# A change to a kernel

A Trainium2 kernel in Tile for eight cores. Each change is traced through the code before it is run; then its result is given, and at the end why.

## The inputs

From the reference program:

~~~python
D_MODEL = 1024
BATCH = 1
SEQ = 256
DEPTH = 1
CHUNK = 64
HEAD_DIM = 64
FOX_HEADS = 8
HGRN_HEADS = 8
FOX_WIDTH = FOX_HEADS * HEAD_DIM
HGRN_WIDTH = HGRN_HEADS * HEAD_DIM
N_BRANCHES = 2
Q_BLOCK = 128
N_EXPERTS = 16
N_GROUPS = 4
EXPERTS_PER_GROUP = N_EXPERTS // N_GROUPS
TOP_K = 2
D_EXPERT = D_MODEL
MOE_BLOCK = 512
LN_EPS = 1e-5
RMS_EPS = 1e-6
MASK_VALUE = -1e30
ALPHA = (2 * DEPTH) ** 0.25
BETA = (8 * DEPTH) ** -0.25
IN_SIZES = (FOX_WIDTH, FOX_WIDTH, FOX_WIDTH, FOX_HEADS, HGRN_WIDTH, HGRN_WIDTH, HGRN_WIDTH, HGRN_WIDTH, N_BRANCHES * D_MODEL)
N_IN = sum(IN_SIZES)
VALUE_SLOTS = (2, 6)
FOX_F_SLOT = 3
kernel_name = 'hybrid_fox_hgrn2_grouped_moe_deepnorm'
_drawn_inputs = setup_float32
def setup_float32(seed: int = 0) -> dict:
    key = jax.random.key(0)
    ks = jax.random.split(key, 24)
    nrm = jax.random.normal
    f32 = jnp.float32
    col_scale = jnp.concatenate([jnp.full((s,), BETA if i in VALUE_SLOTS else 1.0, f32) for i, s in enumerate(IN_SIZES)])
    fox_f_off = sum(IN_SIZES[:FOX_F_SLOT])
    b_in = 0.02 * nrm(ks[4], (DEPTH, N_IN), f32)
    b_in = b_in.at[:, fox_f_off:fox_f_off + FOX_HEADS].add(jnp.linspace(1.0, 4.0, FOX_HEADS))
    return {
        'x': nrm(ks[0], (BATCH, SEQ, D_MODEL), f32),
        'ln_in_g': 1.0 + 0.02 * nrm(ks[1], (D_MODEL,), f32),
        'ln_in_b': 0.02 * nrm(ks[2], (D_MODEL,), f32),
        'w_in': nrm(ks[3], (DEPTH, D_MODEL, N_IN), f32) * D_MODEL ** -0.5 * col_scale,
        'b_in': b_in,
        'w_fox_branch': nrm(ks[5], (DEPTH, FOX_WIDTH, D_MODEL), f32) * FOX_WIDTH ** -0.5 * BETA,
        'hgrn_lb_logits': 0.1 * nrm(ks[6], (DEPTH, HGRN_WIDTH), f32),
        'hgrn_norm_g': 1.0 + 0.02 * nrm(ks[7], (DEPTH, HGRN_WIDTH), f32),
        'w_hgrn_branch': nrm(ks[8], (DEPTH, HGRN_WIDTH, D_MODEL), f32) * HGRN_WIDTH ** -0.5 * BETA,
        'w_mix_out': nrm(ks[9], (DEPTH, D_MODEL, D_MODEL), f32) * D_MODEL ** -0.5 * BETA,
        'b_mix_out': 0.02 * nrm(ks[10], (DEPTH, D_MODEL), f32),
        'ln1_g': 1.0 + 0.02 * nrm(ks[11], (DEPTH, D_MODEL), f32),
        'ln1_b': 0.02 * nrm(ks[12], (DEPTH, D_MODEL), f32),
        'router_w': nrm(ks[13], (D_MODEL, N_EXPERTS), f32) * D_MODEL ** -0.5,
        'router_b': 0.01 * nrm(ks[14], (N_EXPERTS,), f32),
        'expert_w1': nrm(ks[15], (DEPTH, N_EXPERTS, D_MODEL, D_EXPERT), f32) * D_MODEL ** -0.5,
        'expert_w3': nrm(ks[16], (DEPTH, N_EXPERTS, D_MODEL, D_EXPERT), f32) * D_MODEL ** -0.5 * BETA,
        'expert_w2': nrm(ks[17], (DEPTH, N_EXPERTS, D_EXPERT, D_MODEL), f32) * D_EXPERT ** -0.5 * BETA,
        'ln2_g': 1.0 + 0.02 * nrm(ks[18], (DEPTH, D_MODEL), f32),
        'ln2_b': 0.02 * nrm(ks[19], (DEPTH, D_MODEL), f32),
    }
def setup_float32(seed=0):
    import zlib
    import numpy as np
    out = dict(_drawn_inputs(seed))
    spreads = {}
    factors = {'hgrn_norm_g': 22.971,
     'ln2_g': 24.3,
     'ln2_b': 23.848,
     'b_mix_out': 2.724,
     'router_b': 2.692}
    for name, (base, spread) in spreads.items():
        noise = np.random.default_rng([zlib.crc32(name.encode()), seed]).standard_normal(out[name].shape)
        drawn = base * np.exp(spread * noise) if base else spread * noise
        out[name] = __import__('jax').numpy.asarray(drawn.astype(out[name].dtype))
    for name, factor in factors.items():
        out[name] = (out[name] * factor).astype(out[name].dtype)
    return out
def setup_inputs():
    return {k: jnp.asarray(v).astype(jnp.bfloat16) for k, v in setup_float32(0).items()}
~~~

## The kernel

This version passes the check below. Parts that the changes do not touch are left out, as marked.

~~~python
import ml_dtypes
import numpy as np
import concourse.bass as bass
from concourse import mybir
F32 = mybir.dt.float32
BF = mybir.dt.bfloat16
AF = mybir.ActivationFunctionType
OP = mybir.AluOpType
AX = mybir.AxisListType
GROUPS = [list(range(8))]
ALPHA = 2.0 ** 0.25
# ... lines 12 to 17 stand in the diff
    return {
        "w_fox_branch": (None, None, ALL8),
        "w_hgrn_branch": (None, None, ALL8),
        "hgrn_norm_g": (None, ALL8),
        "w_mix_out": (None, ALL8, None),
        "expert_w1": (None, ALL8, None, None),
        "expert_w3": (None, ALL8, None, None),
        "expert_w2": (None, ALL8, None, None),
    }
def _consts():
    i = np.arange(128)
    r, c = i[:, None], i[None, :]
    cols = {}
    cols["U"] = (r <= c)
    levels = []
    masks = []
    for j in range(7):
        m = 64 >> j
        ref = (i // (2 * m)) * 2 * m + m - 1
        right = i > ref
        M = np.zeros((128, 128))
        for t in range(128):
            if right[t]:
                M[ref[t] + 1 : t + 1, t] = 1
            else:
                M[t + 1 : ref[t] + 1, t] = 1
        levels.append(M)
        tr = i[right]
        masks.append(((r // (2 * m)) == (tr[None, :] // (2 * m))) & (~right[:, None]))
    seq = [
        ("U", r <= c),
        ("L4", levels[4]), ("L5", levels[5]), ("L6", levels[6]),
        ("M70", r > c),
        ("L0", levels[0]), ("L1", levels[1]), ("L2", levels[2]), ("L3", levels[3]),
        ("LM", np.concatenate(masks, 1)),
        ("SU", r < c),
        ("MASK", np.where(c > r, -1e30, 0.0)),
        ("B64", ((r // 64) == (c // 64)) / 64.0),
        ("TOK", ((r % 32) == (c % 32)) / 4.0),
        ("SEL", np.concatenate([((r % 16) == (np.arange(32)[None, :] - 16 * t)) for t in range(2)], 1)),
        ("IOTA", np.broadcast_to(np.arange(64)[None, :], (128, 64))),
    ]
    off, arrs, o = {}, [], 0
    for n, a in seq:
        off[n] = o
        arrs.append(np.asarray(a, dtype=np.float64))
        o += a.shape[1]
    C = np.concatenate(arrs, 1).astype(ml_dtypes.bfloat16)
    ident = np.concatenate([np.eye(128), (np.arange(128)[:, None] == np.arange(128)[None, :] // 32)], 1).astype(ml_dtypes.bfloat16)
    own = np.zeros((8, 128, 2, 32))
    for s in range(8):
        for t in range(2):
            for p in range(16):
                own[s, 16 * s + p, t, 16 * t + p] = 1
    return off, C, ident, own.reshape(8, 128, 64).astype(ml_dtypes.bfloat16)
def kernel(tc, ins, outs):
    nc = tc.nc
    out = outs[0]
    PS = bass.MemoryType.PSUM
    off, Cn, identn, ownn = _consts()
    c_dram = nc.inline_tensor(Cn, name="kconst")
    i_dram = nc.inline_tensor(identn, name="kident")
    o_dram = nc.inline_tensor(ownn, name="kown")
    NC = Cn.shape[1]
    V, S, T, G = nc.vector, nc.scalar, nc.tensor, nc.gpsimd
    with tc.tile_pool(name="sb", bufs=1) as sb, tc.tile_pool(name="ps", bufs=8, space=PS) as psp:
        def bank(name, dt=F32):
            return psp.tile([128, 512 if dt == F32 else 1024], dt, name=name, tag="b")
        spid = nc.sync.partition_id()
        vpid = nc.vector.partition_id()
        S.preload_act_table_set(LNEXP)
        x = ins["x"]
        xs = sb.tile([128, 2, 1024], BF, name="xs")
        nc.sync.dma_start(out=xs[:, 0, :], in_=x[0, 0:128, :])
        nc.scalar.dma_start(out=xs[:, 1, :], in_=x[0, 128:256, :])
        ident = sb.tile([128, 256], BF, name="ident")
        nc.scalar.dma_start(out=ident[:], in_=i_dram[:, :])
        lnrow = sb.tile([16, 128], BF, name="lnrow")
        G.dma_start(out=lnrow[0:8, :], in_=ins["ln_in_g"].rearrange("(a b) -> a b", b=128))
        G.dma_start(out=lnrow[8:16, :], in_=ins["ln_in_b"].rearrange("(a b) -> a b", b=128))
        vrow = sb.tile([4, 7, 256], BF, name="vrow")
        VN = ("ln_in_g", "ln_in_b", "b_mix_out", "ln1_g", "ln1_b", "ln2_g", "ln2_b")
        for i_, n in enumerate(VN):
            v = ins[n]
            v = (v if len(v.shape) == 1 else v[0]).rearrange("(q c) -> q c", q=4)
            G.dma_start(out=vrow[:, i_, :], in_=v)
        w_in = ins["w_in"]
        W = sb.tile([128, 8, 706], BF, name="W")
        bro = sb.tile([1, 706], BF, name="bro")
        b_in = ins["b_in"]
        V.memset(W[:, :, 193:194], 0.0)
        V.memset(bro[:, 193:194], 0.0)
        SEGS = ((2056, 2, 512, 64, 194), (1536, 1, 0, 1, 192), (1544, 2, 1536, 64, 322), (0, 3, 512, 64, 0), (3592, 2, 1024, 128, 450))
        def wload(base, nseg, step, n, dst):
            wv = w_in[0].rearrange("(k p) n -> p k n", p=128)
            for s in range(nseg):
                nc.sync.dma_start(
                    out=W[:, :, dst + s * n : dst + (s + 1) * n],
                    in_=wv[:, :, bass.ds(spid * n + (base + s * step), n)],
                )
        def bload(base, nseg, step, n, dst):
            for s in range(nseg):
                nc.sync.dma_start(
                    out=bro[:, dst + s * n : dst + (s + 1) * n],
                    in_=b_in[:, bass.ds(spid * n + (base + s * step), n)],
                )
        for a in SEGS[:4]:
            wload(*a)
        for a in SEGS[:4]:
            bload(*a)
        cst = sb.tile([128, NC], BF, name="cst")
        nc.sync.dma_start(out=cst[:], in_=c_dram[:, :])
        ngrow = sb.tile([1, 64], BF, name="ngrow")
        nc.sync.dma_start(out=ngrow[:], in_=ins["hgrn_norm_g"][:, :])
        wload(*SEGS[4])
        bload(*SEGS[4])
        own = sb.tile([128, 64], BF, name="own")
        nc.sync.dma_start(out=own[:], in_=o_dram[bass.ds(spid, 1), :, :].rearrange("o p f -> (o p) f"))
        WB = sb.tile([128, 8, 128], BF, name="WB")
        nc.sync.dma_start(out=WB[0:64], in_=ins["w_fox_branch"][0].rearrange("(r c) n -> c r n", c=64))
        nc.sync.dma_start(out=WB[64:128], in_=ins["w_hgrn_branch"][0].rearrange("(r c) n -> c r n", c=64))
        WM = sb.tile([128, 1024], BF, name="WM")
        nc.sync.dma_start(out=WM[:], in_=ins["w_mix_out"][0])
        RW = sb.tile([128, 8, 16], BF, name="RW")
        nc.sync.dma_start(out=RW[:], in_=ins["router_w"].rearrange("(k p) e -> p k e", p=128))
        rbrow = sb.tile([1, 16], BF, name="rbrow")
        nc.sync.dma_start(out=rbrow[:], in_=ins["router_b"].rearrange("(o e) -> o e", o=1))
        EW = {}
        chunks = []
        for nm, e in (("expert_w1", 0), ("expert_w3", 0), ("expert_w1", 1), ("expert_w3", 1), ("expert_w2", 0), ("expert_w2", 1)):
            tl = sb.tile([128, 8, 1024], BF, name=f"{nm}_{e}")
            src = ins[nm][0, e].rearrange("(k p) n -> p k n", p=128)
            for k in range(0, 8, 2):
                chunks.append(nc.sync.dma_start(out=tl[:, k : k + 2, :], in_=src[:, k : k + 2, :]))
# ... lines 152 to 166 stand in the diff
        V.memset(ones[:], 1.0)
        eps_ln = sb.tile([128, 1], F32, name="eps_ln")
        V.memset(eps_ln[:], LN_EPS)
        eps_rms = sb.tile([128, 1], F32, name="eps_rms")
        V.memset(eps_rms[:], RMS_EPS)
        one_c = sb.tile([128, 1], F32, name="one_c")
        V.memset(one_c[:], 1.0)
        tokc = sb.tile([128, 128], F32, name="tokc")
        V.tensor_copy(tokc[:], cc("TOK"))
# ... lines 176 to 183 stand in the diff
                V.bn_stats(out=st[:, j, :], in_=xs[:, t, 512 * j : 512 * j + 512])
            mv = sb.tile([128, 2], F32, name=f"mv{t}")
            V.bn_aggr(out=mv[:], in_=st[:].rearrange("p a b -> p (a b)"))
# ... lines 187 to 282 stand in the diff
                sl = slot(h, j)
                hp = slice(64 * h, 64 * h + 64)
                T.matmul(
                    PT[h][:, 64 * j : 64 * j + 64].rearrange("p (n m) -> p n m", m=m),
                    KD[hp, sl, :], right(QD[hp, sl, :], m), start=True, stop=True,
# ... lines 288 to 301 stand in the diff
            T.matmul(o, vH[:, h, :], AD[:, h, :], start=True, stop=False)
            if h == 1:
                T.matmul(o, vH[:, 0, :], AD[:, 2, :], start=False, stop=False)
            for j in range(7):
                m = 64 >> j
                T.matmul(
# ... lines 308 to 313 stand in the diff
        T.matmul(msp[:, 0:128], cc("B64"), sq[:], start=True, stop=True)
# ... lines 315 to 364 stand in the diff
                (r,) = c.sems
                tot = 0
                for d, s_ in zip(dst, src):
                    tot += c.remote_dma_broadcast_einops(d, s_, remote_sem=r, repeat=pat)
                c.wait_inc(r, tot, acquire=[d for d in dst])
        def alltoall(dst, src, pat):
            with tc.collective(replica_groups=GROUPS, shared_outs=[dst], sems=1) as c:
                (r,) = c.sems
                tot = c.remote_dma_broadcast_einops(dst, src, remote_sem=r, rearrange=pat)
                c.wait_inc(r, tot, acquire=[dst])
        allgather([oall[:]], [snd[:]], "R p f -> S p R f")
        gp = bank("gp")
        for gi in range(2):
            o = gp[:, 256 * gi : 256 * gi + 256]
            for k in range(8):
                T.matmul(o, W[:, k, 450 + 128 * gi : 578 + 128 * gi], xT[:, k, :], start=(k == 0), stop=False)
            T.matmul(o, bro[:, 450 + 128 * gi : 578 + 128 * gi], ones256[:], start=False, stop=True)
        gt = sb.tile([128, 512], F32, name="gt", tag="s_gt")
        V.tensor_scalar(gt[:], gp[:], -40.0, None, OP.max)
# ... lines 384 to 389 stand in the diff
                T.matmul(rp[32 * q : 32 * q + 32, 0:256], own[:, 32 * t : 32 * t + 32], xh[:, t, 256 * q : 256 * q + 256], start=(t == 0), stop=(t == 1))
        res = sb.tile([128, 256], F32, name="res")
        V.tensor_tensor(res[:], rp[:, 0:256], vecs["ln_in_g"], OP.mult)
        V.tensor_tensor(res[:], res[:], vecs["ln_in_b"], OP.add)
        V.scalar_tensor_tensor(res[:], res[:], ALPHA, vecs["b_mix_out"], OP.mult, OP.add)
        yF, yH = bank("yF"), bank("yH")
        for r in range(8):
            T.matmul(yF[:, 0:256], WB[0:64, r, :], oall[0:64, r, :], start=(r == 0), stop=(r == 7))
            T.matmul(yH[:, 0:256], WB[64:128, r, :], oall[64:128, r, :], start=(r == 0), stop=(r == 7))
        m1 = sb.tile([128, 256], F32, name="m1")
        m2 = sb.tile([128, 256], F32, name="m2")
        mx = sb.tile([128, 256], BF, name="mx")
        V.tensor_tensor(m1[:], yF[:, 0:256], gt[:, 0:256], OP.mult)
        V.tensor_tensor(m2[:], yH[:, 0:256], gt[:, 256:512], OP.mult)
        V.tensor_tensor(mx[:], m1[:], m2[:], OP.add)
        zs = sb.tile([128, 2, 1024], BF, name="zs")
        def evac(dst, src, i):
            if i % 2 == 0:
                V.tensor_copy(dst, src)
            else:
                S.activation(out=dst, in_=src, func=AF.Copy)
        for t in range(2):
            for n in range(2):
                zp = bank(f"zp{t}{n}")
                T.matmul(zp[:], mx[:, 128 * t : 128 * t + 128], WM[:, 512 * n : 512 * n + 512], start=True, stop=True)
                evac(zs[:, t, 512 * n : 512 * n + 512], zp[:], n)
        zr1 = sb.tile([128, 2, 1024], BF, name="zr1")
        alltoall(zr1[:].rearrange("p t f -> p (t f)"), zs[:].rearrange("p t f -> p (t f)"), "R (S p) f -> S (R p) f")
        def reduce_rows(src, name):
            p = bank(name)
            for q in range(4):
                for t in range(2):
                    T.matmul(p[32 * q : 32 * q + 32, 0:256], cst[:, off["SEL"] + 32 * t : off["SEL"] + 32 * t + 32], src[:, t, 256 * q : 256 * q + 256], start=(t == 0), stop=(t == 1))
            return p
        def layer_norm_rows(z, g, b, name):
            st = sb.tile([128, 6], F32, name=name + "_st")
            V.bn_stats(out=st[:], in_=z[:])
            mv = sb.tile([128, 2], F32, name=name + "_mv")
            V.bn_aggr(out=mv[:], in_=st[:])
            V.scalar_tensor_tensor(mv[:, 1:2], mv[:, 0:1], mv[:, 0:1], mv[:, 1:2], OP.mult, OP.add)
            sp = bank(name + "_sp")
            T.matmul(sp[:, 0:2], tokc[:], mv[:], start=True, stop=True)
            mt = sb.tile([128, 2], F32, name=name + "_mt")
            V.tensor_copy(mt[:], sp[:, 0:2])
            rv = sb.tile([128, 1], F32, name=name + "_rv")
            V.scalar_tensor_tensor(rv[:], mt[:, 0:1], mt[:, 0:1], mt[:, 1:2], OP.mult, OP.subtract)
            S.activation(out=rv[:], in_=rv[:], func=AF.Ln, bias=eps_ln[:], scale=-1.0)
            S.activation(out=rv[:], in_=rv[:], func=AF.Exp, scale=-0.5)
            u = sb.tile([128, 256], F32, name=name + "_u")
            V.scalar_tensor_tensor(u[:], z[:], mt[:, 0:1], g[:], OP.subtract, OP.mult)
            o = sb.tile([128, 256], BF, name=name + "_o")
            V.scalar_tensor_tensor(o[:], u[:], rv[:, 0:1], b, OP.mult, OP.add)
            return o
        z1p = reduce_rows(zr1, "z1p")
        z1 = sb.tile([128, 256], F32, name="z1")
        V.tensor_tensor(z1[:], z1p[:, 0:256], res[:], OP.add)
        x1 = layer_norm_rows(z1, vecs["ln1_g"], vecs["ln1_b"], "l1")
        XW = 1040
        X = sb.tile([32, XW], BF, name="X")
        for q in range(4):
            src, dst = x1[32 * q : 32 * q + 32, :], X[:, 256 * q : 256 * q + 256]
            if q % 2 == 0:
                G.tensor_copy(dst, src)
            else:
                S.activation(out=dst, in_=src, func=AF.Copy)
        xtp = bank("xtp", BF)
        for j in range(2):
            T.transpose(xtp[:, 128 * j : 128 * j + 128], x1[:, 128 * j : 128 * j + 128], ident[:, 0:128])
        x1T = sb.tile([128, 2, 128], BF, name="x1T")
        V.tensor_copy(x1T[:], xtp[:, 0:256].rearrange("p (j t) -> p j t", j=2))
        lgp = bank("lgp")
        for q in range(4):
            for j in range(2):
                T.matmul(lgp[0:32, 0:16], x1T[:, j, 32 * q : 32 * q + 32], RW[:, 2 * q + j, :], start=(q == 0 and j == 0), stop=False)
        T.matmul(lgp[0:32, 0:16], ones[0:1, 0:32], rbrow[:], start=False, stop=True)
        lg = sb.tile([32, 4, 4], F32, name="lg")
        V.tensor_copy(lg[:], lgp[0:32, 0:16].rearrange("p (g e) -> p g e", g=4))
        gm = sb.tile([32, 4], F32, name="gm")
        V.tensor_reduce(gm[:], lg[:], AX.X, OP.max)
        m1x = sb.tile([32, 1], F32, name="m1x")
        V.tensor_reduce(m1x[:], gm[:], AX.X, OP.max)
        V.tensor_scalar(gm[:], gm[:], m1x[:, 0:1], -1e30, OP.is_lt, OP.mult)
        V.tensor_tensor(lg[:], lg[:], gm[:].unsqueeze(2).broadcast_to([32, 4, 4]), OP.add)
# ... lines 473 to 475 left out
        V.tensor_scalar(nm1[:], m1x[:], -1.0, None, OP.mult)
        ew = sb.tile([32, 16], F32, name="ew")
        S.activation(out=ew[:], in_=lg[:].rearrange("p g e -> p (g e)"), func=AF.Exp, bias=nm1[:], scale=1.0)
        den = sb.tile([32, 1], F32, name="den")
        V.scalar_tensor_tensor(ew[:], lg[:].rearrange("p g e -> p (g e)"), t8[:, 1:2], ew[:], OP.is_ge, OP.mult, accum_out=den[:])
        V.reciprocal(den[:], den[:])
        V.tensor_scalar(X[:, 1024:1040], ew[:], den[:, 0:1], None, OP.mult)
        XA = sb.tile([128, 2, XW], BF, name="XA")
        allgather([XA[:, 0, :], XA[:, 1, :]], [X[0:16, :], X[16:32, :]], "R p f -> S (R p) f")
# ... lines 485 to 488 left out
        rkp = bank("rkp")
        T.matmul(rkp[:, 0:4], cc("SU"), mk[:].rearrange("p t e -> p (t e)"), start=True, stop=False)
        T.matmul(rkp[:, 2:4], ones[:], mk[:, 0, :], start=False, stop=True)
        rk = sb.tile([128, 4], F32, name="rk")
        V.scalar_tensor_tensor(rk[:], mk[:].rearrange("p t e -> p (t e)"), 1000.0, rkp[:, 0:4], OP.mult, OP.add)
        V.tensor_scalar(rk[:], rk[:], -1000.0, None, OP.add)
        P = sb.tile([128, 4, CAP], BF, name="P")
        V.tensor_tensor(P[:], cc("IOTA", 64).unsqueeze(1).broadcast_to([128, 4, CAP]), rk[:].unsqueeze(2).broadcast_to([128, 4, CAP]), OP.is_equal)
        PG = sb.tile([128, 4, CAP], BF, name="PG")
        V.tensor_tensor(PG[:], P[:], go[:].rearrange("p t e -> p (t e)").unsqueeze(2).broadcast_to([128, 4, CAP]), OP.mult)
        pgp = bank("pgp", BF)
        for t in range(2):
            T.transpose(pgp[:, 128 * t : 128 * t + 128], PG[:, 2 * t : 2 * t + 2, :].rearrange("p e s -> p (e s)"), ident[:, 0:128])
        PGT = sb.tile([128, 256], BF, name="PGT")
        V.tensor_copy(PGT[:], pgp[:, 0:256])
        xg = sb.tile([128, 8, 128], BF, name="xg", tag="s_D")
        for kg in range(2):
            xp = bank(f"xp{kg}")
            for k in range(4):
                kk = 4 * kg + k
                for t in range(2):
                    T.matmul(xp[:, 128 * k : 128 * k + 128], XA[:, t, 128 * kk : 128 * kk + 128], P[:, 2 * t : 2 * t + 2, :].rearrange("p e s -> p (e s)"), start=(t == 0), stop=(t == 1))
            evac(xg[:, 4 * kg : 4 * kg + 4, :], xp[:].rearrange("p (k s) -> p k s", k=4), kg)
        yp = [bank("yp0"), bank("yp1")]
        hTs = []
        for e in range(2):
            hp_ = {}
            for nm in ("expert_w1", "expert_w3"):
                hb = bank(f"h_{nm}_{e}")
                hp_[nm] = hb
                for m in range(8):
                    for k in range(8):
                        T.matmul(hb[:, CAP * m : CAP * m + CAP], EW[nm, e][:, k, 128 * m : 128 * m + 128], xg[:, k, CAP * e : CAP * e + CAP], start=(k == 0), stop=(k == 7))
            hs = sb.tile([128, 512], F32, name=f"hs{e}", tag="s_gt" if e == 0 else "hs1")
            S.activation(out=hs[:], in_=hp_["expert_w1"][:], func=AF.Silu)
            hT = sb.tile([128, 8, CAP], BF, name=f"hT{e}")
            V.tensor_tensor(hT[:].rearrange("p m s -> p (m s)"), hs[:], hp_["expert_w3"][:], OP.mult)
            hTs.append(hT)
# ... lines 527 to 534 left out
        for t in range(2):
            for n in range(2):
                sp = bank(f"sp{t}{n}")
# ... lines 538 to 540 left out
        alltoall(yr[:].rearrange("p t f -> p (t f)"), ys[:].rearrange("p t f -> p (t f)"), "R (S p) f -> S (R p) f")
        z2p = reduce_rows(yr, "z2p")
        z2 = sb.tile([128, 256], F32, name="z2")
        V.scalar_tensor_tensor(z2[:], x1[:], ALPHA, z2p[:, 0:256], OP.mult, OP.add)
        o2 = layer_norm_rows(z2, vecs["ln2_g"], vecs["ln2_b"], "l2")
        O = sb.tile([32, 1024], BF, name="O", tag="s_QD")
        for q in range(4):
            src, dst = o2[32 * q : 32 * q + 32, :], O[:, 256 * q : 256 * q + 256]
            if q % 2 == 0:
                V.tensor_copy(dst, src)
            else:
                S.activation(out=dst, in_=src, func=AF.Copy)
        OA = oall[:].rearrange("p (t a) f -> p t (a f)", t=2)
        allgather([OA[:, 0, :], OA[:, 1, :]], [O[0:16, :], O[16:32, :]], "R p f -> S (R p) f")
        for t in range(2):
            nc.sync.dma_start(out=out[0, 128 * t : 128 * t + 128, :], in_=OA[:, t, :])
~~~

## The check

Each version is built for the chip and then run in the instruction-level simulator with its race detector on. The run must end, and the outputs must be finite and agree with the reference within bounds. A version can fail by a data race, a semaphore race, a deadlock, NaN or inf, wrong values, a read of memory that it has not written, or a refusal by the build. The simulator fills memory that was never written with NaN and refuses most reads of bytes that still belong to an earlier tile. Tile gives a tile its slot at its first write; tiles of one tag take their slots in the order in which the code first writes them, while other ready work may be reordered; a deadlock over slots is found when the kernel is built. The race detector takes semaphore waits and drains, with what follows from them, as order. Queue order serves between TensorE's matmuls and transposes, except in the row-tile case below; on another engine it does not order a compute instruction's write after an earlier compute instruction's read, whatever the distance. It also counts as data races, when nothing orders them, two engines on one PSUM bank and 32-partition quadrant, reads included; two matmuls from different row tiles of one tiling mode into one bank and quadrant; and two Pool instructions in which different Q7 cores both read or both write the same 16 partitions, the cores being counted from each operand's start partition. A wait on an engine's compute instruction covers its earlier compute instructions. Most reads of SBUF or PSUM bytes last written under another tensor's name are refused, padding included.

## Change 1, to the kernel above

~~~diff
--- before.py
+++ after.py
@@ -12,6 +12,7 @@
 LN_EPS = 1e-5
 RMS_EPS = 1e-6
 CAP = 64
+LAG = 2
 LNEXP = "natural_log_exp_and_others"
 ALL8 = ("core_a", "core_b", "hbm")
 def input_shard_spec():
@@ -152,15 +153,8 @@
             EW[nm, e] = tl
         def gate_chunk(i, inst):
             tc.add_manual_dep(chunks[i].ins, inst.ins.name, mybir.DependencyInfo(mybir.DependencyClass.Sync, mybir.DependencyReason.DATA), reason="pace")
-        vecs = {}
-        for i_ in range(0, 7, 2):
-            n = min(2, 7 - i_)
-            vp = bank(f"vp{i_}")
-            T.matmul(vp[:, 0 : 256 * n], ident[0:4, 128:256], vrow[:, i_ : i_ + n, :], start=True, stop=True)
-            vt = sb.tile([128, n, 256], BF, name=f"vt{i_}")
-            S.activation(out=vt[:], in_=vp[:, 0 : 256 * n].rearrange("p (a b) -> p a b", a=n), func=AF.Copy)
-            for a in range(n):
-                vecs[VN[i_ + a]] = vt[:, a, :]
+        for i_ in range(LAG, 24):
+            gate_chunk(i_, chunks[i_ - LAG])
         def cc(name, n=128):
             return cst[:, off[name] : off[name] + n]
         ones = sb.tile([128, 128], BF, name="ones")
@@ -176,8 +170,9 @@
         lnp = bank("lnp", BF)
         T.transpose(lnp[:, 0:16], lnrow[:], ident[0:16, 0:16])
         lngb = sb.tile([128, 16], F32, name="lngb")
-        V.tensor_copy(lngb[:], lnp[:, 0:16])
         xh = sb.tile([128, 2, 1024], BF, name="xh")
+        pt = [bank(f"pt{kg}", BF) for kg in range(2)]
+        mvs = []
         for t in range(2):
             st = sb.tile([128, 2, 6], F32, name=f"st{t}")
             for j in range(2):
@@ -187,96 +182,130 @@
             rs = sb.tile([128, 1], F32, name=f"rs{t}")
             S.activation(out=rs[:], in_=mv[:, 1:2], func=AF.Ln, bias=eps_ln[:], scale=1.0)
             S.activation(out=rs[:], in_=rs[:], func=AF.Exp, scale=-0.5)
+            mvs.append((mv, rs))
             V.tensor_scalar(xh[:, t, :], xs[:, t, :], mv[:, 0:1], rs[:, 0:1], OP.subtract, OP.mult)
+            for kk in range(8):
+                kg, k = kk // 4, kk % 4
+                T.transpose(pt[kg][:, 256 * k + 128 * t : 256 * k + 128 * t + 128], xh[:, t, 128 * kk : 128 * kk + 128], ident[:, 0:128])
+        V.tensor_copy(lngb[:], lnp[:, 0:16])
         xT = sb.tile([128, 8, 256], BF, name="xT")
-        for kg in range(2):
-            pt = bank(f"pt{kg}", BF)
-            for k in range(4):
-                for t in range(2):
-                    kk = 4 * kg + k
-                    T.transpose(pt[:, 256 * k + 128 * t : 256 * k + 128 * t + 128], xh[:, t, 128 * kk : 128 * kk + 128], ident[:, 0:128])
-            for k in range(4):
-                kk = 4 * kg + k
-                src = pt[:, 256 * k : 256 * k + 256]
-                if k % 2 == 0:
-                    V.tensor_scalar(xT[:, kk, :], src, lngb[:, kk : kk + 1], lngb[:, 8 + kk : 9 + kk], OP.mult, OP.add)
-                else:
-                    S.activation(out=xT[:, kk, :], in_=src, func=AF.Identity, bias=lngb[:, 8 + kk : 9 + kk], scale=lngb[:, kk : kk + 1])
-        tokp = [bank(f"tokp{t}") for t in range(2)]
+        for kk in range(8):
+            kg, k = kk // 4, kk % 4
+            src = pt[kg][:, 256 * k : 256 * k + 256]
+            if kk % 2 == 0 or kk == 7:
+                V.tensor_scalar(xT[:, kk, :], src, lngb[:, kk : kk + 1], lngb[:, 8 + kk : 9 + kk], OP.mult, OP.add)
+            else:
+                S.activation(out=xT[:, kk, :], in_=src, func=AF.Identity, bias=lngb[:, 8 + kk : 9 + kk], scale=lngb[:, kk : kk + 1])
+        ones256 = sb.tile([1, 256], BF, name="ones256")
+        V.memset(ones256[:], 1.0)
+        tokp = bank("tokp")
+        tv = tokp[:, 0:388].rearrange("p (t n) -> p t n", t=2)
         for t in range(2):
             for k in range(8):
-                T.matmul(tokp[t][:, 0:194], xT[:, k, 128 * t : 128 * t + 128], W[:, k, 128:322], start=(k == 0), stop=False)
-            T.matmul(tokp[t][:, 0:194], ones[0:1, :], bro[:, 128:322], start=False, stop=True)
+                T.matmul(tv[:, t, :], xT[:, k, 128 * t : 128 * t + 128], W[:, k, 128:322], start=(k == 0), stop=False)
+            T.matmul(tv[:, t, :], ones[0:1, :], bro[:, 128:322], start=False, stop=True)
         dmp = bank("dmp")
         for qi, c0 in enumerate((194, 322, 386)):
+            for k in range(8):
+                for h in range(2):
+                    o = dmp[64 * h : 64 * h + 64, 128 * qi : 128 * qi + 128]
+                    T.matmul(o, W[:, k, c0 : c0 + 64], xT[:, k, 128 * h : 128 * h + 128], start=(k == 0), stop=False)
             for h in range(2):
                 o = dmp[64 * h : 64 * h + 64, 128 * qi : 128 * qi + 128]
-                for k in range(8):
-                    T.matmul(o, W[:, k, c0 : c0 + 64], xT[:, k, 128 * h : 128 * h + 128], start=(k == 0), stop=False)
                 T.matmul(o, bro[:, c0 : c0 + 64], ones[0:1, :], start=False, stop=True)
         qkp = bank("qkp")
         for k in range(8):
             T.matmul(qkp[:, 0:256], W[:, k, 0:128], xT[:, k, :], start=(k == 0), stop=False)
-        ones256 = sb.tile([1, 256], BF, name="ones256")
-        V.memset(ones256[:], 1.0)
         T.matmul(qkp[:, 0:256], bro[:, 0:128], ones256[:], start=False, stop=True)
         za = sb.tile([128, 2, 66], F32, name="za")
         zr = sb.tile([128, 2, 66], F32, name="zr")
-        for t in range(2):
-            S.activation(out=za[:, t, :], in_=tokp[t][:, 64:130], func=AF.Abs)
-            V.tensor_scalar(zr[:, t, :], tokp[t][:, 64:130], -1.0, 0.0, OP.mult, OP.max)
+        S.activation(out=za[:], in_=tv[:, :, 64:130], func=AF.Abs)
         S.activation(out=za[:], in_=za[:], func=AF.Exp, scale=-1.0)
+        V.tensor_scalar(zr[:], tv[:, :, 64:130], -1.0, 0.0, OP.mult, OP.max)
         S.activation(out=za[:], in_=za[:], func=AF.Ln, bias=one_c[:])
-        V.tensor_tensor(zr[:], zr[:], za[:], OP.add)
         sph = sb.tile([128, 2, 66], BF, name="sph")
         spl = sb.tile([128, 2, 66], BF, name="spl")
+        V.tensor_tensor(zr[:], zr[:], za[:], OP.add)
         V.tensor_copy(sph[:], zr[:])
         V.tensor_tensor(spl[:], zr[:], sph[:], OP.subtract)
         vF = sb.tile([128, 2, 64], BF, name="vF")
         vH = sb.tile([128, 2, 64], BF, name="vH")
-        for t in range(2):
-            V.tensor_copy(vF[:, t, :], tokp[t][:, 0:64])
-            V.tensor_copy(vH[:, t, :], tokp[t][:, 130:194])
         EA, EB = bank("EA"), bank("EB")
-        for h in range(2):
-            bo = off["L4"] if h == 0 else off["U"]
-            for dst, co in ((EA, off["L0"]), (EB, bo)):
-                o = dst[64 * h : 64 * h + 64, :]
-                T.matmul(o, sph[:, h, 2:66], cst[:, co : co + 512], start=True, stop=False)
-                T.matmul(o, spl[:, h, 2:66], cst[:, co : co + 512], start=False, stop=True)
-        D = sb.tile([128, 8, 128], BF, name="D", tag="s_D")
-        S.activation(out=D[:, 0:4, :], in_=EA[:].rearrange("p (a b) -> p a b", a=4), func=AF.Exp, scale=-1.0)
-        S.activation(out=D[:, 4:8, :], in_=EB[:].rearrange("p (a b) -> p a b", a=4), func=AF.Exp, scale=-1.0)
+        for dst, cos in ((EA, (off["L0"], off["L0"])), (EB, (off["L4"], off["U"]))):
+            for hl, sp_ in enumerate((sph, spl)):
+                for h in range(2):
+                    T.matmul(dst[64 * h : 64 * h + 64, :], sp_[:, h, 2:66], cst[:, cos[h] : cos[h] + 512], start=(hl == 0), stop=(hl == 1))
         xc = sb.tile([128, 3, 128], F32, name="xc")
         V.tensor_scalar(xc[:, 0, :], dmp[:, 0:128], -1.0, -40.0, OP.mult, OP.max)
         V.tensor_scalar(xc[:, 1:3, :], dmp[:, 128:384].rearrange("p (a b) -> p a b", a=2), -40.0, None, OP.max)
         sg = sb.tile([128, 3, 128], F32, name="sg")
-        S.activation(out=sg[:], in_=xc[:], func=AF.Exp, scale=-1.0)
-        S.activation(out=sg[:], in_=sg[:], func=AF.Ln, bias=one_c[:])
         kq = sb.tile([128, 3, 128], BF, name="kq")
         sgx = sb.tile([128, 2, 128], F32, name="sgx")
+        D = sb.tile([128, 8, 128], BF, name="D", tag="s_D")
+        S.activation(out=sg[:, 0:2, :], in_=xc[:, 0:2, :], func=AF.Exp, scale=-1.0)
+        S.activation(out=sg[:, 0:2, :], in_=sg[:, 0:2, :], func=AF.Ln, bias=one_c[:])
         S.activation(out=kq[:, 0, :], in_=sg[:, 0, :], func=AF.Exp, scale=-1.0)
-        S.activation(out=sgx[:], in_=sg[:, 1:3, :], func=AF.Exp, scale=-1.0)
+        S.activation(out=sgx[:, 0, :], in_=sg[:, 1, :], func=AF.Exp, scale=-1.0)
         V.tensor_tensor(kq[:, 1, :], sgx[:, 0, :], dmp[:, 128:256], OP.mult)
-        ngp = bank("ngp")
-        T.matmul(ngp[0:64, 0:1], ngrow[:, :], ones[0:1, 0:1], start=True, stop=True)
-        T.matmul(ngp[64:128, 0:1], ngrow[:, :], ones[0:1, 0:1], start=True, stop=True)
-        ng = sb.tile([128, 1], F32, name="ng")
-        V.tensor_copy(ng[:], ngp[:, 0:1])
-        gg = sb.tile([128, 128], F32, name="gg")
-        V.scalar_tensor_tensor(gg[:], sgx[:, 1, :], ng[:, 0:1], dmp[:, 256:384], OP.mult, OP.mult)
+        S.activation(out=D[:, 0:4, :], in_=EA[:].rearrange("p (a b) -> p a b", a=4), func=AF.Exp, scale=-1.0)
+        S.activation(out=D[:, 4:8, :], in_=EB[:].rearrange("p (a b) -> p a b", a=4), func=AF.Exp, scale=-1.0)
+        qT = sb.tile([64, 256], BF, name="qT")
+        kT = sb.tile([64, 256], BF, name="kT")
+        V.tensor_scalar(qT[:], qkp[0:64, 0:256], 0.125, None, OP.mult)
+        V.tensor_copy(kT[:], qkp[64:128, 0:256])
+        V.tensor_copy(vH[:], tv[:, :, 130:194])
+        V.tensor_copy(vF[:], tv[:, :, 0:64])
+        spb = sb.tile([128, 4, 128], BF, name="spb")
+        G.tensor_copy(spb[:, 0:2, :], sph[:, :, 0:1].broadcast_to([128, 2, 128]))
+        G.tensor_copy(spb[:, 2:4, :], spl[:, :, 0:1].broadcast_to([128, 2, 128]))
         KD = sb.tile([128, 8, 128], BF, name="KD", tag="s_KD")
         QD = sb.tile([128, 8, 128], BF, name="QD", tag="s_QD")
-        V.tensor_tensor(KD[:], D[:], kq[:, 0:1, :].broadcast_to([128, 8, 128]), OP.mult)
-        V.tensor_tensor(QD[:], D[:], kq[:, 1:2, :].broadcast_to([128, 8, 128]), OP.mult)
+        for a in range(2):
+            sl = slice(4 * a, 4 * a + 4)
+            V.tensor_tensor(KD[:, sl, :], D[:, sl, :], kq[:, 0:1, :].broadcast_to([128, 4, 128]), OP.mult)
+            V.tensor_tensor(QD[:, sl, :], D[:, sl, :], kq[:, 1:2, :].broadcast_to([128, 4, 128]), OP.mult)
         kx = sb.tile([128, 128], BF, name="kx")
         V.tensor_copy(kx[64:128, :], KD[0:64, 7, :])
+        scp = bank("scp")
+        scs = (scp[:, 0:128], scp[:, 128:384])
+        def fox_scores(qb):
+            sc, n = scs[qb], 128 * (qb + 1)
+            T.matmul(sc[:, 0:n], qT[:, 128 * qb : 128 * qb + 128], kT[:, 0:n], start=True, stop=False)
+            T.matmul(sc[:, n - 128 : n], ident[:, 0:128], cc("MASK"), start=False, stop=False)
+            for t in range(qb + 1):
+                for hl in range(2):
+                    T.matmul(sc[:, 128 * t : 128 * t + 128], spb[:, 2 * hl + t, :], cc("U"), start=False, stop=(t == qb and hl == 1))
+                    if t == 0 and qb == 1:
+                        T.matmul(sc[:, 128:256], spb[:, 2 * hl + t, :], ones[:], start=False, stop=False)
+        pes, pTs = {}, {}
+        def fox_softmax(qb):
+            sc, n = scs[qb], 128 * (qb + 1)
+            nm = sb.tile([128, 1], F32, name=f"nm{qb}")
+            V.tensor_reduce(nm[:], sc[:, 0:n], AX.X, OP.max, negate=True)
+            pe = sb.tile([128, n], F32, name=f"pe{qb}")
+            sm = sb.tile([128, 1], F32, name=f"sm{qb}")
+            S.activation(out=pe[:], in_=sc[:, 0:n], func=AF.Exp, bias=nm[:], scale=1.0, accum_out=sm[:])
+            V.reciprocal(sm[:], sm[:])
+            pb = sb.tile([128, n], BF, name=f"pb{qb}")
+            V.tensor_scalar(pb[:], pe[:], sm[:, 0:1], None, OP.mult)
+            pes[qb] = pb
+        def fox_trans(qb):
+            n = 128 * (qb + 1)
+            ptp = bank(f"ptp{qb}", BF)
+            for kb in range(qb + 1):
+                T.transpose(ptp[:, 128 * kb : 128 * kb + 128], pes[qb][:, 128 * kb : 128 * kb + 128], ident[:, 0:128])
+            pT = sb.tile([128, n], BF, name=f"pT{qb}")
+            S.activation(out=pT[:], in_=ptp[:, 0:n], func=AF.Copy)
+            pTs[qb] = pT
+        fox_scores(1)
+        fox_scores(0)
         def slot(h, j):
             return j if j < 4 else (j if h == 0 else j + 1)
         def right(ap, m):
             return ap.rearrange("p (n two m) -> p n two m", two=2, m=m)[:, :, 1, :]
         PT = [bank(f"PT{h}") for h in range(2)]
-        PD = [bank(f"PD{h}") for h in range(2)]
+        PD = bank("PD")
+        PDs = (scp[:, 384:512], PD[:, 0:128])
         for j in range(7):
             m = 64 >> j
             for h in range(2):
@@ -288,14 +317,18 @@
                 )
         for h in range(2):
             hp = slice(64 * h, 64 * h + 64)
-            T.matmul(PD[h][:, 0:128], kq[hp, 0, :], kq[hp, 1, :], start=True, stop=True)
-        T.matmul(PD[1][:, 128:256], kx[64:128, :], QD[64:128, 4, :], start=True, stop=True)
+            T.matmul(PDs[h], kq[hp, 0, :], kq[hp, 1, :], start=True, stop=True)
+        T.matmul(PD[:, 128:256], kx[64:128, :], QD[64:128, 4, :], start=True, stop=True)
+        fox_softmax(1)
         AT = sb.tile([128, 2, 448], BF, name="AT")
         AD = sb.tile([128, 3, 128], BF, name="AD")
         for h in range(2):
             V.tensor_tensor(AT[:, h, :], PT[h][:, 0:448], cst[:, off["LM"] : off["LM"] + 448], OP.mult)
-            V.tensor_tensor(AD[:, h, :], PD[h][:, 0:128], ident[:, 0:128], OP.mult)
-        S.activation(out=AD[:, 2, :], in_=PD[1][:, 128:256], func=AF.Copy)
+        for h in range(2):
+            V.tensor_tensor(AD[:, h, :], PDs[h], ident[:, 0:128], OP.mult)
+        S.activation(out=AD[:, 2, :], in_=PD[:, 128:256], func=AF.Copy)
+        fox_trans(1)
+        fox_softmax(0)
         oTp = bank("oTp")
         for h in range(2):
             o = oTp[64 * h : 64 * h + 64, 0:128]
@@ -308,6 +341,16 @@
                     right(o, m), vH[:, h, :], AT[:, h, 64 * j : 64 * j + 64].rearrange("p (n m) -> p n m", m=m),
                     start=False, stop=(j == 6),
                 )
+        ngp = bank("ngp")
+        T.matmul(ngp[0:64, 0:1], ngrow[:, :], ones[0:1, 0:1], start=True, stop=True)
+        T.matmul(ngp[64:128, 0:1], ngrow[:, :], ones[0:1, 0:1], start=True, stop=True)
+        ng = sb.tile([128, 1], F32, name="ng")
+        S.activation(out=ng[:], in_=ngp[:, 0:1], func=AF.Copy)
+        S.activation(out=sg[:, 2, :], in_=xc[:, 2, :], func=AF.Exp, scale=-1.0)
+        S.activation(out=sg[:, 2, :], in_=sg[:, 2, :], func=AF.Ln, bias=one_c[:])
+        S.activation(out=sgx[:, 1, :], in_=sg[:, 2, :], func=AF.Exp, scale=-1.0)
+        gg = sb.tile([128, 128], F32, name="gg")
+        V.scalar_tensor_tensor(gg[:], sgx[:, 1, :], ng[:, 0:1], dmp[:, 256:384], OP.mult, OP.mult)
         sq = sb.tile([128, 128], BF, name="sq")
         S.activation(out=sq[:], in_=oTp[:, 0:128], func=AF.Square)
         msp = bank("msp")
@@ -315,50 +358,17 @@
         rr = sb.tile([128, 128], F32, name="rr")
         S.activation(out=rr[:], in_=msp[:, 0:128], func=AF.Ln, bias=eps_rms[:])
         S.activation(out=rr[:], in_=rr[:], func=AF.Exp, scale=-0.5)
-        V.tensor_tensor(rr[:], rr[:], gg[:], OP.mult)
-        snd = sb.tile([128, 256], BF, name="snd")
-        for h in range(2):
-            hp = slice(64 * h, 64 * h + 64)
-            V.tensor_tensor(snd[64:128, 128 * h : 128 * h + 128], oTp[hp, 0:128], rr[hp, :], OP.mult)
-        qT = sb.tile([64, 256], BF, name="qT")
-        kT = sb.tile([64, 256], BF, name="kT")
-        S.activation(out=qT[:], in_=qkp[0:64, 0:256], func=AF.Copy, scale=0.125)
-        S.activation(out=kT[:], in_=qkp[64:128, 0:256], func=AF.Copy)
-        spb = sb.tile([128, 4, 128], BF, name="spb")
-        for t in range(2):
-            V.tensor_copy(spb[:, t, :], sph[:, t, 0:1].broadcast_to([128, 128]))
-            V.tensor_copy(spb[:, 2 + t, :], spl[:, t, 0:1].broadcast_to([128, 128]))
-        pTs = []
-        for qb in range(2):
-            sc = bank(f"sc{qb}")
-            n = 128 * (qb + 1)
-            T.matmul(sc[:, 0:n], qT[:, 128 * qb : 128 * qb + 128], kT[:, 0:n], start=True, stop=False)
-            T.matmul(sc[:, n - 128 : n], ident[:, 0:128], cc("MASK"), start=False, stop=False)
-            for t in range(qb + 1):
-                for hl in range(2):
-                    last = t == qb and hl == 1
-                    T.matmul(sc[:, 128 * t : 128 * t + 128], spb[:, 2 * hl + t, :], cc("U"), start=False, stop=last and True)
-                    if t == 0 and qb == 1:
-                        T.matmul(sc[:, 128:256], spb[:, 2 * hl + t, :], ones[:], start=False, stop=False)
-            nm = sb.tile([128, 1], F32, name=f"nm{qb}")
-            V.tensor_reduce(nm[:], sc[:, 0:n], AX.X, OP.max, negate=True)
-            pe = sb.tile([128, n], F32, name=f"pe{qb}")
-            sm = sb.tile([128, 1], F32, name=f"sm{qb}")
-            S.activation(out=pe[:], in_=sc[:, 0:n], func=AF.Exp, bias=nm[:], scale=1.0, accum_out=sm[:])
-            V.reciprocal(sm[:], sm[:])
-            pb = sb.tile([128, n], BF, name=f"pb{qb}")
-            V.tensor_scalar(pb[:], pe[:], sm[:, 0:1], None, OP.mult)
-            ptp = bank(f"ptp{qb}", BF)
-            for kb in range(qb + 1):
-                T.transpose(ptp[:, 128 * kb : 128 * kb + 128], pb[:, 128 * kb : 128 * kb + 128], ident[:, 0:128])
-            pT = sb.tile([128, n], BF, name=f"pT{qb}")
-            V.tensor_copy(pT[:], ptp[:, 0:n])
-            pTs.append(pT)
+        fox_trans(0)
         oF = bank("oF")
         for qb in range(2):
             for kb in range(qb + 1):
                 T.matmul(oF[0:64, 128 * qb : 128 * qb + 128], vF[:, kb, :], pTs[qb][:, 128 * kb : 128 * kb + 128], start=(kb == 0), stop=(kb == qb))
+        snd = sb.tile([128, 256], BF, name="snd")
+        V.tensor_tensor(rr[:], rr[:], gg[:], OP.mult)
         S.activation(out=snd[0:64, :], in_=oF[0:64, 0:256], func=AF.Copy)
+        for h in range(2):
+            hp = slice(64 * h, 64 * h + 64)
+            V.tensor_tensor(snd[64:128, 128 * h : 128 * h + 128], oTp[hp, 0:128], rr[hp, :], OP.mult)
         oall = sb.tile([128, 8, 256], BF, name="oall")
         def allgather(dst, src, pat):
             with tc.collective(replica_groups=GROUPS, shared_outs=[d for d in dst], sems=1) as c:
@@ -384,6 +394,15 @@
         S.activation(out=gt[:], in_=gt[:], func=AF.Exp, scale=-1.0)
         S.activation(out=gt[:], in_=gt[:], func=AF.Ln, bias=one_c[:])
         S.activation(out=gt[:], in_=gt[:], func=AF.Exp, scale=-1.0)
+        vecs = {}
+        for i_ in range(0, 7, 2):
+            n = min(2, 7 - i_)
+            vp = bank(f"vp{i_}")
+            T.matmul(vp[:, 0 : 256 * n], ident[0:4, 128:256], vrow[:, i_ : i_ + n, :], start=True, stop=True)
+            vt = sb.tile([128, n, 256], BF, name=f"vt{i_}")
+            S.activation(out=vt[:], in_=vp[:, 0 : 256 * n].rearrange("p (a b) -> p a b", a=n), func=AF.Copy)
+            for a in range(n):
+                vecs[VN[i_ + a]] = vt[:, a, :]
         rp = bank("rp")
         for q in range(4):
             for t in range(2):
~~~

### Trace

1. The hunks in order.
   - `LAG = 2` is added.
   - The `vecs` block (`vp*` banks, `vt*` tiles) leaves the head; `gate_chunk(i_, chunks[i_ - LAG])` runs for 2..23.
   - The `lngb` copy moves later, and `pt` becomes two banks allocated up front, with transposes inside the `t` loop.
   - `xT` evacuation is re-split, with kk=7 on VectorE.
   - `tokp` becomes one bank with view `tv`.
   - The `dmp` loops are interleaved over `h`, and the `EA`/`EB` loops are reordered.
   - `sg`, `sgx`, `KD`, `QD` are computed in parts; `qT`, `kT` move to VectorE and `spb` to GpSimd.
   - A bank `scp` holds both score blocks and PD of head 0.
   - Fox softmax and transposes are interleaved with the HGRN part; `ngp`, `gg`, `snd` move later.
   - `vecs` is rebuilt after `gt`.

2. Pacing. `chunks` has 6 × 4 = 24 entries, so trips run from chunk 2 on 0, through chunk 12 on 10, to chunk 23 on 21. Does the edge point backwards? `add_manual_dep(chunks[i].ins, inst.ins.name, ...)` puts the dependent first. The description of `issue_after`, an edge "to `ins` from each instruction", uses the same direction. Chunk i therefore waits on chunk i-2, which was issued earlier on the same queue. The EW tiles are untagged, each with its own slot, and no chunk waits on compute. The later sync DMAs are the final outputs. No cycle forms.

3. `pt` banks. Trip t=0, kk=0 writes pt[0] columns 0..127. Trip t=0, kk=7 writes pt[1] at 768..895. Trip t=1, kk=7 writes 896..1023, the end of the bf16 bank. Could the interleaving clear something? A bf16 transpose clears bits only and always overwrites, with even unit-step runs here, so data stays. Evacuation reads 256k..256k+255 after both trips. ScalarE and VectorE both read pt[1], but these are accesses to one tensor, whose same-bank pairs across engines are serialized. `lngb` is written before its first use in `xT`.

4. `tokp`. `tv` covers 388 columns of 512; t=0 is 0..193 and t=1 is 194..387. Does the t=1 `start=True` break t=0? It clears bits over the whole bank (Trainium skill, PSUM page), but t=0 has already issued its bias matmul, its last. Matmuls complete in program order, and same-bank TensorE pairs keep queue order. `za` and `zr` are [128,2,66], matching `tv[:, :, 64:130]`; `vF` reads 0:64 and `vH` 130:194, as before.

5. `dmp` interleaved. At qi=0, k=0, h=0 starts on partitions 0..63, then h=1 starts on 64..127. Would the second start clear the first group's bits? The zero region is the bank times the quadrants written: quadrants 0,1 against 2,3. They are independent. For qi=1, the starts come after both qi=0 bias matmuls. The bias matmuls all use row 0, so one row tile.

6. `EA`/`EB`. The sequence is sph h0 start, sph h1 start, spl h0, spl h1, again on separate quadrants. Constants: EA uses L0 for both, while EB uses L4 for h0 and U for h1, equal to the old `bo`. Each moving operand is 512 columns, one bank. KD slot 7 of h0 still comes from M70, which `kx` copies.

7. `scp`, the densest sharing. Block 1 takes columns 128..383, block 0 takes 0..127, PD of head 0 takes 384..511; nothing overlaps. Do three groups with starts interleave? `fox_scores(1)` issues start over 256 columns, MASK on the last 128, U and ones for t=0, then U for t=1, and ends. Only then does `fox_scores(0)` start, and PD head 0 afterwards. Could the scheduler pull block 0's start ahead while `spb` is awaited? Its region shares the bank of the same tensor, and such TensorE pairs hold queue order, so the clear lands after block 1 finishes.

8. Row tiles. In `scp`, `qT`/`kT` use partitions 0..63 and `kq[0:64]` also, so one 64-row tile. `PD` takes `kq[64:128]` and `kx[64:128]`, both tile 64. PT0 and PT1 stay separate. No bank and quadrant sees two row tiles of one mode.

9. Readers of `scp`: VectorE reduce, ScalarE exp, VectorE for `AD[:, 0, :]`. ACT against DVE on one bank would collide, but all are one tensor, so semaphores separate them. The same holds for `dmp`, `oTp` and `PD`.

10. PSUM slots, first writes: lnp, pt0, pt1, tokp, dmp, qkp, EA, EB fill 8. Then scp, PT0, PT1 take the slots of lnp, pt0, pt1, whose readers need nothing later. PD, ptp1, oTp, ngp take those of tokp, qkp, EA, EB, read by work before `scp` or independent of it. With dmp held until `gg`, live tiles are dmp, scp, PT0, PT1, PD, ptp1, oTp, ngp, exactly 8. Does msp block? PT0 is released by `AT`, which needs only PT0 and `cst`, so a slot comes. `gg` needs ngp, already placed. ptp0 and oF follow after PT1, PD or ptp1. No cycle.

11. Engine legality. `G.tensor_copy(spb...)` reads `sph`/`spl` in SBUF with a step-0 broadcast and touches no PSUM. Both copies start at partition 0, so each core keeps its partitions. `spb` 0..1 holds high parts and 2..3 low parts, matching `2 * hl + t`. VectorE takes one PSUM tensor in `qT`, `kT`, `gg`, `AD`. `kT` moves partitions 64..127 to 0..63 over 64 lanes, the kind of shift `kx` makes.

12. Partial computations. `sg[:, 0:2]` feeds `kq[:,0]` and `sgx[:,0]`; `sg[:, 2]` is written before `sgx[:,1]`, and that before `gg`. KD/QD halves 0..3 and 4..7 cover all 8 slots before `kx`. `pes[1]` is set before `fox_trans(1)`, `pes[0]` before `fox_trans(0)`, and `pTs` both before `oF`. `snd` 0..63 and 64..127 are both written before the gather.

13. `vecs` is filled before its first use in `res`. It rests on `ident[0:4, 128:256]` and `vrow`, both loaded at the head. Its vp banks follow gp, with earlier banks releasable. SBUF tile names and sizes are the same as before, so no sum is needed.

14. Weighing: no fault emerges. The riskiest new access is the three groups in `scp`, closed by the sequential calls `fox_scores(1)`, `fox_scores(0)`, then PD, in same-bank queue order. Next is the pacing edge, closed by its pointing to an earlier chunk. The forecast is a pass.

Verdict before the run: it passes the check (chance of passing: 86 in 100).

### Result

The version passed the check.

## Why change 1 passed

A near version failed with a data race:

~~~text
concourse.bass_interp.WorkerRaceCondition: Worker process crashed during simulation: 1 (exit code 1), 2 (exit code 1), 3 (exit code 1), 4 (exit code 1), 5 (exit code 1), 6 (exit code 1), 7 (exit code 1), 8 (exit code 1)
[cut]
~~~

From that version to this one:

~~~diff
--- before.py
+++ after.py
@@ -306,4 +306,5 @@
         PT = [bank(f"PT{h}") for h in range(2)]
         PD = bank("PD")
+        PDs = (scp[:, 384:512], PD[:, 0:128])
         for j in range(7):
             m = 64 >> j
@@ -317,6 +318,6 @@
         for h in range(2):
             hp = slice(64 * h, 64 * h + 64)
-            T.matmul(PD[:, 128 * h : 128 * h + 128], kq[hp, 0, :], kq[hp, 1, :], start=True, stop=True)
-        T.matmul(PD[:, 256:384], kx[64:128, :], QD[64:128, 4, :], start=True, stop=True)
+            T.matmul(PDs[h], kq[hp, 0, :], kq[hp, 1, :], start=True, stop=True)
+        T.matmul(PD[:, 128:256], kx[64:128, :], QD[64:128, 4, :], start=True, stop=True)
         fox_softmax(1)
         AT = sb.tile([128, 2, 448], BF, name="AT")
@@ -324,6 +325,7 @@
         for h in range(2):
             V.tensor_tensor(AT[:, h, :], PT[h][:, 0:448], cst[:, off["LM"] : off["LM"] + 448], OP.mult)
-        V.tensor_tensor(AD[:, 0:2, :], PD[:, 0:256].rearrange("p (a b) -> p a b", a=2), ident[:, 0:128].unsqueeze(1).broadcast_to([128, 2, 128]), OP.mult)
-        S.activation(out=AD[:, 2, :], in_=PD[:, 256:384], func=AF.Copy)
+        for h in range(2):
+            V.tensor_tensor(AD[:, h, :], PDs[h], ident[:, 0:128], OP.mult)
+        S.activation(out=AD[:, 2, :], in_=PD[:, 128:256], func=AF.Copy)
         fox_trans(1)
         fox_softmax(0)
~~~

The place that could break most easily is the pair of diagonal products, one per head. `kq[hp, 0, :]` takes its contraction rows from partitions 0..63 for h=0 and 64..127 for h=1, so the two matmuls sit in different row tiles of one tiling mode. Each writes all 128 output partitions, hence every quadrant of its bank.

The check counts two such matmuls in one bank and quadrant as a race, and TensorE queue order does not serve across row tiles. The Trainium skill's PSUM page says the same of the chip: different row tiles may not access one bank at the same time.

In the near version both went to `PD[:, 128 * h : 128 * h + 128]`, disjoint columns of one bank, with nothing but the queue between them. The message says only that the workers crashed with a race condition and names no pair. The likely pair is h=0 against h=1 there; h=0 against the `kx[64:128, :]` product breaks the same rule.

`PDs = (scp[:, 384:512], PD[:, 0:128])` parts them. Head 0 joins `scp`, where `qT` and `kT` also start at partition 0 with 64 rows; the 128-row matmuls there are another tiling mode. `PD` keeps only row-64 operands, and the `PT` products already have one bank per head.

The trace in hindsight. The forecast was right. Step 8 decided it: it puts `qT`/`kT` and `kq[0:64]` in one row tile, keeps `PD` to tile 64, and ends "No bank and quadrant sees two row tiles of one mode". Step 14 nevertheless called the three groups in `scp` the riskiest access, although the near version failed on the row tiles of `PD`.

Step 10 counts the first eight banks correctly and is right to pass over dmp, which stays held until `gg` reads it. Which freed slot each later bank takes is its assumption, since no printed line fixes that assignment. Step 9 is loose in "The same holds for `dmp`": ScalarE reads `oTp` and `PD` beside VectorE, but only VectorE reads `dmp`, so no ScalarE and VectorE pair arises there. The pass settles the slot doubt for the build and the pacing edges of step 2.

To carry over. When K=64 matmuls with operands at partitions 0 and 64 are packed into shared PSUM banks, list the row tile of every writer of each bank and quadrant; disjoint columns and TensorE queue order do not separate two row tiles of one mode.
